# A change to a kernel

A Trainium2 kernel in raw Bass. Each change is traced through the code before it is run; then its result is given, and at the end why.

## The inputs

From the reference program:

~~~python
D_MODEL = 1024
BATCH = 1
SEQ = 512
DEPTH = 2
MIX_W = 768
XATT_HEADS = 4
XATT_DH = 64
XATT_W = XATT_HEADS * XATT_DH
MEM_LEN = 256
CONV_K = 3
ML_HEADS = 6
ML_DH = MIX_W // ML_HEADS
CHUNK = 128
D_IN_CONV = 3 * MIX_W + XATT_W
D_IN_MLSTM = 4 * MIX_W + 2 * ML_HEADS + XATT_W
N_CONV = (DEPTH + 1) // 2
N_MLSTM = DEPTH // 2
N_EXPERTS = 32
N_GROUPS = 8
EXPERTS_PER_GROUP = N_EXPERTS // N_GROUPS
TOP_K = 2
D_FF = 512
MOE_BLOCK = 128
ALPHA = (2.0 * DEPTH) ** 0.25
BETA = (8.0 * DEPTH) ** -0.25
LN_EPS = 1e-5
kernel_name = "hybrid_conv_mlstm_xattn_moe_deepnorm"
_drawn_inputs = setup_inputs
def setup_inputs(seed: int = 0) -> dict:
    key = jax.random.key(seed)
    ks = jax.random.split(key, 20)
    f32 = jnp.float32
    nrm = lambda k, s, sc: jax.random.normal(k, s, f32) * sc
    gate_i = nrm(ks[5], (N_MLSTM, ML_HEADS), 0.1)
    gate_f = jax.random.uniform(ks[6], (N_MLSTM, ML_HEADS), f32, 3.0, 6.0)
    return {
        "x": nrm(ks[0], (BATCH, SEQ, D_MODEL), 1.0),
        "mem": nrm(ks[1], (BATCH, MEM_LEN, D_MODEL), 1.0),
        "conv_w_in": nrm(ks[2], (N_CONV, D_MODEL, D_IN_CONV), D_MODEL ** -0.5),
        "conv_w": nrm(ks[3], (N_CONV, CONV_K, MIX_W), CONV_K ** -0.5),
        "mlstm_w_in": nrm(ks[4], (N_MLSTM, D_MODEL, D_IN_MLSTM), D_MODEL ** -0.5),
        "mlstm_gate_b": jnp.concatenate([gate_i, gate_f], axis=-1),
        "mlstm_norm_g": 1.0 + nrm(ks[7], (N_MLSTM, MIX_W), 0.02),
        "w_kv_mem": nrm(ks[8], (DEPTH, D_MODEL, 2 * XATT_W), D_MODEL ** -0.5),
        "w_out": nrm(ks[9], (DEPTH, MIX_W + XATT_W, D_MODEL), (MIX_W + XATT_W) ** -0.5 * BETA),
        "ln1_g": 1.0 + nrm(ks[10], (DEPTH, D_MODEL), 0.02),
        "ln1_b": nrm(ks[11], (DEPTH, D_MODEL), 0.02),
        "ln2_g": 1.0 + nrm(ks[12], (DEPTH, D_MODEL), 0.02),
        "ln2_b": nrm(ks[13], (DEPTH, D_MODEL), 0.02),
        "router_w": nrm(ks[14], (D_MODEL, N_EXPERTS), D_MODEL ** -0.5),
        "router_b": nrm(ks[15], (N_EXPERTS,), 0.01),
        "w_gate": nrm(ks[16], (DEPTH, N_EXPERTS, D_MODEL, D_FF), D_MODEL ** -0.5),
        "w_up": nrm(ks[17], (DEPTH, N_EXPERTS, D_MODEL, D_FF), D_MODEL ** -0.5),
        "w_down": nrm(ks[18], (DEPTH, N_EXPERTS, D_FF, D_MODEL), D_FF ** -0.5 * BETA),
    }
def setup_inputs(seed=0):
    import zlib
    import numpy as np
    out = dict(_drawn_inputs(seed))
    spreads = {}
    factors = {'mlstm_norm_g': 3.743}
    for name, (base, spread) in spreads.items():
        noise = np.random.default_rng([zlib.crc32(name.encode()), seed]).standard_normal(out[name].shape)
        drawn = base * np.exp(spread * noise) if base else spread * noise
        out[name] = __import__('jax').numpy.asarray(drawn.astype(out[name].dtype))
    for name, factor in factors.items():
        out[name] = (out[name] * factor).astype(out[name].dtype)
    return out
~~~

## The kernel

This version passes the check below. Parts that the changes do not touch are left out, as marked.

~~~python
import concourse.bass as bass
from concourse import mybir
from contextlib import ExitStack
F32 = mybir.dt.float32
F32R = mybir.dt.float32r
BF16 = mybir.dt.bfloat16
I32 = mybir.dt.int32
U32 = mybir.dt.uint32
ALU = mybir.AluOpType
ACT = mybir.ActivationFunctionType
AX = mybir.AxisListType
P = 128
D_MODEL = 1024
SEQ = 512
# ... lines 15 to 20 left out
ML_HEADS = 6
ML_DH = MIX_W // ML_HEADS
# ... lines 23 to 30 left out
TT = SEQ // P
KT = D_MODEL // P
# ... lines 33 to 47 left out
class Chain:
# ... lines 49 to 52 left out
    def then(self, ins):
        ins.then_inc(self.sem, 1)
        self.n += 1
        self.eng.wait_ge(self.sem, self.n)
def build_trunk(nc, x, xT_in, memT_in, conv_slabs, conv_qm, mlstm_w_in, smalls, w_kv_mem, w_out,
                ln1_g, ln1_b, ln2_g, ln2_b, w_pack, out):
    ctx = ExitStack()
    with ctx:
# ... lines 61 to 63 left out
        def sem(name, at=ctx):
# ... lines 65 to 80 left out
        before = sb("before", [P, P], BF16)
# ... lines 82 to 109 left out
        bank = [ctx.enter_context(nc.psum_tensor(f"bank{i}", [P, 512], F32)) for i in range(8)]
# ... lines 111 to 144 left out
        class Attention:
# ... lines 146 to 154 left out
            def pe(self, pe, step, p):
                rows = [slice(64 * j, 64 * j + 64) for j in range(2)]
                if step == "S":
                    if p:
                        pe.wait_ge(self.copied, 4 * p)
                    for t in range(TT):
                        for j in range(2):
                            last = nc.tensor.matmul(self.scores(j, t), self.qmT[rows[j], p, t * P:(t + 1) * P],
                                                    self.kT[rows[j], p, :], start=True, stop=True)
                    last.then_inc(self.scored, 1)
                elif step == "T":
# ... lines 166 to 172 left out
                else:
# ... lines 174 to 176 left out
                    for m in range(MT):
                        for j in range(2):
                            h = 2 * p + j
                            last = nc.tensor.matmul(bank[5][rows[j], :], self.v[:, m, 64 * h:64 * h + 64],
                                                    self.probsT[:, 2 * j + m, :], start=(m == 0), stop=(m == MT - 1))
                    last.then_inc(self.valued, 1)
            def dve(self, dve, step, p):
                if step == "S":
# ... lines 185 to 201 left out
                elif step == "T":
# ... lines 203 to 211 left out
            def act(self, act, step, p):
                if step != "S":
# ... lines 214 to 233 left out
        def conv_blocks(ph, pad, onehot, ln_rows):
            s = lambda n: sem(n, ph)
            slab = [R0[:, i * 3072:(i + 1) * 3072].rearrange("p (j k n) -> p j k n", j=3, k=KT) for i in range(2)]
            w_half = [halves_at(f"w_half{i}", [P, KT, P], ring_at + 4 * (6144 + 2048 * i), ring_at + 4 * (7168 + 2048 * i))
# ... lines 238 to 344 left out
            def conv_pe(pe):
                pe.wait_ge(const_ready, 1)
                n = 0
                for st in script:
# ... lines 349 to 353 left out
                    else:
# ... lines 355 to 363 left out
                        for k in range(KT):
# ... lines 365 to 373 left out
                            else:
                                (w_hi, w_lo), (x_hi, x_lo) = w_half[i % 3], x_half
                                for w, xh in ((w_hi, x_hi), (w_hi, x_lo), (w_lo, x_hi)):
                                    last = nc.tensor.matmul(o[:, :], w[:, k, :], xh[:, k, :],
                                                            start=(k == 0 and w is w_hi and xh is x_hi),
                                                            stop=(k == KT - 1 and w is w_lo))
                        last.then_inc(projected, 1)
                        n += 1
            def conv_act(act):
                n = 0
                for st in split_script:
                    kind = st[0]
                    if kind == "W":
                        raw = raw_weights(act, st[1])
                        place_free(act, st[1])
                        nc.scalar.copy(w_half[st[1] % 3][0][:, :, :], raw).then_inc(w_hi_ready, 1)
# ... lines 390 to 417 left out
            def conv_dve(dve):
# ... lines 419 to 422 left out
                for st in split_script:
                    kind = st[0]
                    if kind == "W":
                        raw, (hi, lo) = raw_weights(dve, st[1]), w_half[st[1] % 3]
# ... lines 427 to 429 left out
                        k = st[1]
                        dve.wait_ge(x_hi_ready, k + 1)
                        nc.vector.tensor_tensor(x_half[1][:, k, :], x_raw[:, k, :], x_half[0][:, k, :],
                                                ALU.subtract).then_inc(x_ready, 1)
                    elif kind == "O":
                        k = st[1]
                        dve.wait_ge(out_hi, k + 1)
                        nc.vector.tensor_tensor(w_out_half[0][1][:, k, :], w_out_raw[0][:, k, :],
                                                w_out_half[0][0][:, k, :], ALU.subtract)
                    elif kind in ("S", "T", "V"):
                        att.dve(dve, kind, st[1])
                    elif kind in ("xin", "bg"):
                        if st == ("xin", 0):
                            dve.wait_ge(in_small, 16)
                        dve.wait_ge(projected, n + 1)
                        f, o = st[1], bank[2 + n % UB]
                        ub, cb = u[:, f % 2, :], cv[:, f % 2, :]
                        if kind == "xin":
                            evacuated(dve, n - 1)
                            ins = nc.vector.tensor_tensor(ub[:, 2:SEQ + 2], cgate[:, f % 2, :], o[:, :], ALU.mult)
                            ins.then_inc(by_dve, 1)
                            dve.wait_ge(by_dve, 2 * f + 1)
                            then(nc.vector.tensor_scalar(cb, ub[:, 0:SEQ], conv_taps[:, 0, f:f + 1], None, ALU.mult))
                            for j in (1, 2):
                                then(nc.vector.scalar_tensor_tensor(cb, ub[:, j:SEQ + j], conv_taps[:, j, f:f + 1],
                                                                    cb, ALU.mult, ALU.add))
                        else:
                            nc.vector.tensor_tensor(headsT[:, f, :], cb, o[:, :], ALU.mult).then_inc(by_dve, 1)
                            dve.wait_ge(by_dve, 2 * f + 2)
                    if kind in [z[0] for z in units]:
                        n += 1
            def products_done(eng):
                eng.wait_ge(projected, len(units))
            def all_read(eng):
                evacuated(eng, len(units) - 1)
                evacuated(eng, len(units) - 2)
                evacuated(eng, len(units) - 3)
            def heads_valued(eng):
                eng.wait_ge(att.valued, 2)
            def head_ready(eng, k):
                if k < 6:
                    eng.wait_ge(by_dve, 2 * k + 2)
                else:
                    eng.wait_ge(att.out, k - 5)
            def taps_done(eng):
                eng.wait_ge(by_dve, 12)
            return conv_sp, conv_pool, conv_pe, conv_act, conv_dve, dict(
                products_done=products_done, all_read=all_read, heads_valued=heads_valued, head_ready=head_ready, taps_done=taps_done)
        def route_memory(l, at):
            names = (("score", TT, N_EXPERTS), ("both", TT, N_EXPERTS), ("total", TT, 1),
                     ("local", TT, PER_GROUP), ("rest", TT, PER_GROUP))
            mem_l = {n: sb(f"{n}_{l}", [P, *dims], at=at) for n, *dims in names}
            mem_l["onehot"] = sb(f"onehot_{l}", [P, TT, N_GROUPS, SLOTS], BF16, at=at)
            mem_l["taken"] = sb(f"taken_{l}", [P, TT, N_EXPERTS + N_GROUPS], BF16, at=at)
            mem_l["gate_parts"] = sb(f"gate_parts_{l}", [P, TT, 3, PER_GROUP], BF16, at=at)
            return mem_l
        def gates_of_picks(mem_l, ready):
            V, then = nc.vector, dve_chain.then
            score, taken, both, total, local, rest, parts = (mem_l[n] for n in (
                "score", "taken", "both", "total", "local", "rest", "gate_parts"))
            then(V.tensor_tensor(both[:, :, :], score[:, :, :], taken[:, :, 0:N_EXPERTS], ALU.mult))
            then(V.tensor_reduce(total[:, :, :], both[:, :, :], AX.X, ALU.add))
            then(V.reciprocal(total[:, :, :], total[:, :, :]))
            then(V.tensor_tensor(gate_of_expert[:, :, :], both[:, :, :], total[:, :, :].broadcast_to([P, TT, N_EXPERTS]), ALU.mult))
            then(V.tensor_reduce(local[:, :, :], gate_of_expert[:, :, :].rearrange("p t (g j) -> p t j g", j=PER_GROUP),
                                 AX.X, ALU.add))
            then(V.tensor_copy(parts[:, :, 0, :], local[:, :, :]))
            then(V.tensor_tensor(rest[:, :, :], local[:, :, :], parts[:, :, 0, :], ALU.subtract))
            then(V.tensor_copy(parts[:, :, 1, :], rest[:, :, :]))
            V.tensor_tensor(parts[:, :, 2, :], rest[:, :, :], parts[:, :, 1, :], ALU.subtract).then_inc(ready, 1)
        def out_blocks(l, ph, mem_l, pad, ln_rows, conv, xgT0, ln2_rows, xturned, xcopied, stored, indexed):
            s = lambda n: sem(f"p1_{n}_{l}", ph)
            score, taken, onehot = mem_l["score"], mem_l["taken"], mem_l["onehot"]
            own = lambda n, *d: sb(f"{n}_{l}", [P, *d], at=ph)
            ln_g, ln_b = ln_rows[:, 0:D_MODEL], ln_rows[:, D_MODEL:2 * D_MODEL]
            gw, shares, logit = own("gw", 2, KT, N_EXPERTS), own("shares", 2, N_EXPERTS), own("logit", N_EXPERTS)
            sel, rank, best = own("sel", N_EXPERTS), own("rank", N_EXPERTS), own("best", N_EXPERTS)
            lead = own("lead", N_GROUPS, PER_GROUP, PER_GROUP)
            spare = own("spare", 1)
            gsum, gfirst, top = own("gsum", N_GROUPS), own("gfirst", N_GROUPS), own("top", 2)
            slot1, idx_f, most = own("slot1", TT, N_GROUPS), own("idx_f", N_GROUPS), own("most", 3)
            turned_x = [pad[:, 1024 * i:1024 * (i + 1)].rearrange("p (k s) -> p k s", k=KT) for i in range(2)]
            first_rows = pad[:, 2048:2560].rearrange("p (t j r) -> p t j r", t=TT, j=2)
            hi_ready, lo_ready, hi1_ready, lo1_ready = s("hi"), s("lo"), s("hi1"), s("lo1")
            gw_ready, gw_summed, gw_read = s("gw_ready"), s("gw_summed"), s("gw_read")
            in_ln, a_done, b_done, half_summed, summed = s("in_ln"), s("a"), s("b"), s("half_summed"), s("summed")
            turned, copied, routed, scaled_logit, scored = s("turned"), s("copied"), s("routed"), s("logit"), s("scored")
            var_ready, std_ready, inv_ready, normed = s("var"), s("std"), s("inv"), s("normed")
            chosen, counted, first_marked, marked, coded = s("chosen"), s("counted"), s("first"), s("marked"), s("coded")
            CODE_BANK, FIRST_BANK, T_BANK, GW_BANK = bank[1], bank[2:4], bank[6:8], bank[6]
            CODES, PICKED, POS_AT = 2 + PER_GROUP, N_EXPERTS + N_GROUPS, 256
            w_raw, w_half = w_out_raw, w_out_half
            h_half = halves_at(f"heads_half_{l}", [P, KT, SEQ], xT_at, place_at(8))
            logits_of = lambda t: bank[t % 2][:, 0:N_EXPERTS]
            pos_of = lambda t: bank[t % 2][:, POS_AT:POS_AT + PICKED]
            totals = CODE_BANK[:, POS_AT:POS_AT + PICKED]
            def out_sp(sp):
                if conv:
                    conv["taps_done"](sp)
                for row, dst in ((ln1_g, ln_g), (ln1_b, ln_b)):
                    sp.dma_start(dst[:, :], row[l].unsqueeze(0).broadcast_to([P, D_MODEL])).then_inc(in_ln, 16)
                if conv:
                    conv["products_done"](sp)
                    conv["heads_valued"](sp)
                for n in range(EARLY[l], 4):
                    load_unit(sp, l, n)
                sp.wait_ge(a_done, TT)
                for n in (4, 5):
                    load_unit(sp, l, n)
                for t in range(TT - 1):
                    sp.wait_ge(normed, t + 1)
                    sp.dma_start(x1_dram[l].rearrange("(t p h) d -> p t (h d)", t=TT, h=2)[:, t, :],
                                 x_sb[:, t, :]).then_inc(stored, 16)
                sp.wait_ge(b_done, TT)
                for n in (6, 7, 8):
                    load_unit(sp, l, n)
            def out_pe(pe):
                def project(o, n, t, k):
                    (w_hi, w_lo), (h_hi, h_lo) = ((a[:, k, :] for a in w_half[n]), (a[:, k, t * P:(t + 1) * P] for a in h_half))
# ... lines 549 to 554 stand in the diff
                    for k in ks:
                        if t == 0:
                            pe.wait_ge(lo1_ready, k + 1)
                        last = project(bank[4 + t % 2], 1, t, k)
                    if ks[-1] == KT - 1:
                        last.then_inc(b_done, 1)
                def turn(t, b):
                    if b == 0:
                        pe.wait_ge(half_summed, t + 1)
                    else:
                        pe.wait_ge(summed, t + 1)
                    if t == 0 and b == 0:
                        pe.wait_ge(gw_read, 1)
                    if t:
                        pe.wait_ge(copied, 2 * t - 1 + b)
                    for j in range(4):
                        k = 4 * b + j
                        last = nc.tensor.transpose(T_BANK[b][:, j * P:(j + 1) * P], x_sb[:, t, k * P:(k + 1) * P], ident[:, :])
                    last.then_inc(turned, 1)
                def route(t, b):
                    pe.wait_ge(copied, 2 * t + b + 1)
                    if b == 0 and t < 2:
                        pe.wait_ge(half_summed, t + 1)
                    elif b == 0:
                        pe.wait_ge(first_marked, t - 1)
                    for k in range(4 * b, 4 * b + 4):
                        last = nc.tensor.matmul(logits_of(t), turned_x[t % 2][:, k, :],
                                                gw[:, 0, k, :], start=(k == 0), stop=(k == KT - 1))
                    if b:
                        last.then_inc(routed, 1)
                def count(t):
                    pe.wait_ge(chosen, t + 1)
                    for q in range(t + 1):
                        last = nc.tensor.matmul(pos_of(t), before[:, :] if q == t else ones_bf[:, :],
                                                taken[:, q, :], start=(q == 0), stop=(q == t))
                    last.then_inc(counted, 1)
                def clear_first(h):
                    pe.wait_ge(half_summed, 3 + h)
                    nc.tensor.matmul(FIRST_BANK[h][:, :], ones_bf[:, :], zero_bf[:, :].broadcast_to([P, 512]), start=True, stop=False)
                def pick_first(t, h):
                    pe.wait_ge(first_marked, t + 1)
                    pe.wait_ge(normed, t + 1)
                    for c in range(4):
                        at = 512 * h + c * P
                        last = nc.tensor.matmul(FIRST_BANK[h][:, c * P:(c + 1) * P], x_sb[:, t, at:at + P],
                                                first_rows[:, t, :, :].rearrange("p j r -> p (j r)"),
                                                start=False, stop=(t == TT - 1 and c == 3))
                    if t == TT - 1:
# ... lines 603 to 614 stand in the diff
                second(0, range(0, 4))
                turn(0, 0)
                second(0, range(4, KT))
                for t in range(1, TT):
                    second(t, range(0, 2))
                    if t >= 2:
                        count(t - 2)
                    turn(t - 1, 1)
                    turn(t, 0)
                    second(t, range(2, 4))
                    route(t - 1, 0)
                    route(t - 1, 1)
                    second(t, range(4, 6))
                    if t == TT - 1:
                        route(t, 0)
                    second(t, range(6, KT))
                count(TT - 2)
                for h in range(2):
                    clear_first(h)
                turn(TT - 1, 1)
                pick_first(0, 0)
                route(TT - 1, 1)
                pick_first(0, 1)
                for t in (1, 2):
                    for h in range(2):
                        pick_first(t, h)
                count(TT - 1)
                for h in range(2):
                    pick_first(TT - 1, h)
            def code_rows(pe):
                for t in range(TT):
                    pe.wait_ge(marked, t + 1)
                    for g in range(N_GROUPS):
                        at = (g * TT + t) * CODES
                        last = nc.tensor.matmul(CODE_BANK[:, at:at + CODES], onehot[:, t, g, :], slot_code[:, t, :],
                                                start=True, stop=True)
                for q in range(TT):
                    last = nc.tensor.matmul(totals, ones_bf[:, :], taken[:, q, :], start=(q == 0), stop=(q == TT - 1))
                last.then_inc(coded, 1)
            def out_act(act):
                def turned_in(t, b):
                    act.wait_ge(turned, 2 * t + b + 1)
                    if t >= 2:
                        act.wait_ge(routed, t - 1)
                    nc.scalar.copy(turned_x[t % 2][:, 4 * b:4 * b + 4, :],
                                   T_BANK[b][:, :].rearrange("p (k s) -> p k s", k=4)).then_inc(copied, 1)
                def sqrt_next():
                    nc.scalar.activation(spare[:, :], eps_col[:, :], ACT.Sqrt)
                def squash(t):
                    act.wait_ge(scaled_logit, t + 1)
                    nc.scalar.activation(score[:, t, :], logit[:, :], ACT.Sigmoid).then_inc(scored, 1)
                act.wait_ge(in_w_out[l], 16)
                if conv:
                    conv["products_done"](act)
                for k in range(KT):
                    if conv:
                        conv["head_ready"](act, k)
                    else:
                        nc.scalar.copy(w_half[0][0][:, k, :], w_raw[0][:, k, :])
                    nc.scalar.copy(h_half[0][:, k, :], headsT[:, k, :]).then_inc(hi_ready, 1)
                for k in range(KT):
                    nc.scalar.copy(w_half[1][0][:, k, :], w_raw[1][:, k, :]).then_inc(hi1_ready, 1)
                sqrt_next()
                turned_in(0, 0)
                for t in range(TT):
                    turned_in(t, 1)
                    if t < TT - 1:
                        turned_in(t + 1, 0)
                    std_of_tile(act, t, var_ready, std_ready)
                    squash(t)
                    if t < TT - 1:
                        sqrt_next()
                for h in range(2):
                    act.wait_ge(xturned, h + 1)
                    if h == 0:
                        act.wait_ge(b_done, TT)
                    nc.scalar.copy(xgT0[:, 4 * h:4 * h + 4, :],
                                   FIRST_BANK[h][:, :].rearrange("p (c r) -> p c r", c=4)).then_inc(xcopied, 1)
                act.wait_ge(normed, TT)
                act.dma_start(x1_dram[l].rearrange("(t p h) d -> p t (h d)", t=TT, h=2)[:, TT - 1, :],
                              x_sb[:, TT - 1, :]).then_inc(stored, 16)
            def out_dve(dve):
# ... lines 697 to 756 left out
                for k in range(KT):
                    dve.wait_ge(hi_ready, k + 1)
                    if not conv:
                        V.tensor_tensor(w_half[0][1][:, k, :], w_raw[0][:, k, :], w_half[0][0][:, k, :], ALU.subtract)
                    V.tensor_tensor(h_half[1][:, k, :], headsT[:, k, :], h_half[0][:, k, :], ALU.subtract).then_inc(lo_ready, 1)
                for k in range(KT):
                    dve.wait_ge(hi1_ready, k + 1)
                    V.tensor_tensor(w_half[1][1][:, k, :], w_raw[1][:, k, :], w_half[1][0][:, k, :],
# ... lines 765 to 771 left out
                for t in range(TT):
                    dve.wait_ge(a_done, t + 1)
# ... lines 774 to 823 left out
        def expert_phase(l, mem_l):
# ... lines 825 to 827 left out
            with ph:
# ... lines 829 to 872 left out
                with nc.Block() as block:
# ... lines 874 to 937 left out
                    def _(pe):
# ... lines 939 to 1001 left out
                        def combine(e):
# ... lines 1003 to 1009 left out
                            for n in range(2):
                                rows = slice(64 * n, 64 * n + 64)
                                last = nc.tensor.matmul(ACC[n][:, :], gateT[e // 2 % 2][rows, e % 2, :], y[e % 2][rows, :],
# ... lines 1013 to 1125 left out
                    def _(dve):
# ... lines 1127 to 1138 left out
                        def mark_gates(q):
                            g, h = q // 2, slice(2 * (q % 2), 2 * (q % 2) + 2)
# ... lines 1141 to 1228 left out
        def later_blocks(l, ph, x1_rows, to_rows, ln_g, ln_b, scattered):
# ... lines 1230 to 1250 left out
            def turns(eng, step, begin=None, before=None, after=None):
                top = eng.value_load(most_rows[0:1, 0:1], min_val=0, max_val=SEQ)
                with eng.If(top > BLK):
                    if before:
                        before()
                    with eng.Fori(0, SEQ // BLK) as b:
                        with eng.If(top > b * BLK):
                            if begin:
                                begin(b)
                            with eng.Fori(0, N_EXPERTS) as e:
                                step(e, b * N_EXPERTS + e, b)
# ... lines 1262 to 1269 left out
            def later_sp(sp):
# ... lines 1271 to 1275 left out
                def step(e, n, b):
# ... lines 1277 to 1284 left out
                turns(sp, step, before=before, after=after)
            def later_pool(pool):
                def step(e, n, b):
# ... lines 1288 to 1293 left out
                turns(pool, step)
            def later_pe(pe):
# ... lines 1296 to 1298 left out
                def step(e, n, b):
# ... lines 1300 to 1346 left out
                turns(pe, step, before=before)
            def later_act(act):
                def step(e, n, b):
# ... lines 1350 to 1354 left out
                turns(act, step, after=after)
            def later_dve(dve):
# ... lines 1357 to 1366 left out
                def step(e, n, b):
# ... lines 1368 to 1415 left out
                turns(dve, step, begin, before, after)
            return later_sp, later_pool, later_pe, later_act, later_dve
        def mlstm_phase():
# ... lines 1419 to 1421 left out
            with ph:
                s = lambda n: sem("p4_" + n, ph)
                w_half = w1_half
# ... lines 1425 to 1448 left out
                w_hi_ready, w_lo_ready = s("w_hi"), s("w_lo")
# ... lines 1450 to 1505 left out
                with nc.Block() as block:
# ... lines 1507 to 1521 left out
                    def _(pe):
                        x_hi, x_lo = x2_half
                        i = m = 0
                        for kind, n in script:
# ... lines 1526 to 1543 left out
                            if kind != "wide":
                                bank_free(pe, m)
                                cols_of = 32 + ML_HEADS if kind == "gates" else P
                                hi, lo = (a[:, :].rearrange("p (k n) -> p k n", k=KT) for a in w_half[i % 4])
# ... lines 1548 to 1554 left out
                            else:
                                hi, lo = (a[:, :].rearrange("p (k n) -> p k n", k=2) for a in w_half[i % 4])
# ... lines 1557 to 1560 left out
                                for t in range(TT):
                                    if n % 4 == 0:
                                        bank_free(pe, m + t)
                                    z = slice(t * P, (t + 1) * P)
# ... lines 1565 to 1578 left out
                    def _(act):
                        act_chain.bind(act)
                        then = act_chain.then
                        def take_out(m):
# ... lines 1583 to 1587 left out
                            elif what != "v":
                                o = bank[b]
                                act.wait_ge(projected, ended(m))
                                if what == "qm":
                                    ins = nc.scalar.copy(qmT[:, n, :], o[:, :])
                                elif what == "q":
                                    ins = nc.scalar.copy(qT[:, n, :], o[:, :])
                                elif what == "k":
                                    ins = nc.scalar.mul(kT[:, n, :], o[:, :], ML_DH ** -0.5)
                                else:
                                    nc.scalar.copy(v_aug[:, n, 4:6, 0:ML_DH], o[:, 0:256].rearrange("p (h d) -> p h d", h=2))
                                    ins = nc.scalar.activation(ogate[:, n, 0:256], o[:, 256:512], ACT.Sigmoid)
                                ins.then_inc(by_act, 1)
                        def gate_rows():
                            act.wait_ge(m_ready, 1)
                            for c in range(N_CHUNKS):
                                z = slice(c * P, (c + 1) * P)
# ... lines 1605 to 1610 left out
                        for st in split_script:
# ... lines 1612 to 1618 left out
                            elif kind == "W":
# ... lines 1620 to 1623 left out
                                for part, of in raw:
                                    last = nc.scalar.copy(of(w_half[i % 4][0]), part)
# ... lines 1626 to 1631 left out
                    def _(dve):
# ... lines 1633 to 1636 left out
                        for st in split_script:
# ... lines 1638 to 1645 left out
                            elif kind == "W":
                                i = st[1]
                                raw, (hi, lo) = raw_weights(dve, i), w_half[i % 4]
# ... lines 1649 to 1652 left out
                            elif kind == "gates":
# ... lines 1654 to 1658 left out
                                ins = V.tensor_scalar(log_f, o[32:32 + ML_HEADS, :], gate_bias[32:32 + ML_HEADS, :], None, ALU.add)
                                ins.then_inc(by_dve, 1)
# ... lines 1661 to 1666 left out
                                for c in range(N_CHUNKS):
                                    z = slice(c * P, (c + 1) * P)
                                    then(V.tensor_tensor_scan(b_row[:, z], t_row[:, z], log_f[:, z], 0.0, ALU.mult, ALU.add))
                                then(V.tensor_tensor(in_gate, in_gate, b_row, ALU.subtract))
                                for c in range(N_CHUNKS):
                                    z = slice(c * P, (c + 1) * P)
                                    at_last = slice((c + 1) * P - 1, (c + 1) * P)
# ... lines 1674 to 1693 left out
        def cell_phase(ph, locals_of):
# ... lines 1695 to 1703 left out
            w_hi, w_lo, o_done, o_out = s("w_hi"), s("w_lo"), s("o_done"), s("o_out")
# ... lines 1705 to 1712 left out
            with nc.Block() as block:
# ... lines 1714 to 1718 left out
                def _(pe):
                    x_hi, x_lo = x2_half
                    o_steps = [(c, k) for c in range(N_CHUNKS) for k in range(KT)]
                    def open_gates(n):
                        for _ in range(n):
# ... lines 1724 to 1726 left out
                            if c == 0 and k == 6:
                                pe.wait_ge(w_lo, 1)
                            hi, lo = (by_2(a)[:, k % 2, :] for a in o_half[k // 2])
                            z = slice(c * P, (c + 1) * P)
# ... lines 1731 to 1735 left out
                    def front(c, fill):
                        z = slice(c * P, (c + 1) * P)
# ... lines 1738 to 1810 left out
                def _(act):
# ... lines 1812 to 1824 left out
                    nc.scalar.copy(by_2(o_half[3][0]), last_raw).then_inc(w_hi, 1)
# ... lines 1826 to 1836 left out
                def _(dve):
# ... lines 1838 to 1916 left out
                    dve.wait_ge(w_hi, 1)
                    V.tensor_tensor(by_2(o_half[3][1]), last_raw, by_2(o_half[3][0]), ALU.subtract).then_inc(w_lo, 1)
# ... lines 1919 to 1966 left out
        at = 320 + DEPTH * KT * i
# ... lines 1968 to 1987 left out
~~~

## The check

Each version is built for the chip and then run in the instruction-level simulator with its race detector on. The run must end, and the outputs must be finite and agree with the reference within bounds. A version can fail by a data race, a semaphore race, a deadlock, NaN or inf, wrong values, a read of memory that it has not written, or a refusal by the build. The simulator fills memory that was never written with NaN and refuses most reads of bytes that still belong to an earlier tile. The race detector takes semaphore waits and drains, with what follows from them, as order. Queue order serves between TensorE's matmuls and transposes, except in the row-tile case below; on another engine it does not order a compute instruction's write after an earlier compute instruction's read, whatever the distance. It also counts as data races, when nothing orders them, two engines on one PSUM bank and 32-partition quadrant, reads included; two matmuls from different row tiles of one tiling mode into one bank and quadrant; and two Pool instructions in which different Q7 cores both read or both write the same 16 partitions, the cores being counted from each operand's start partition. A wait on an engine's compute instruction covers its earlier compute instructions. Most reads of SBUF or PSUM bytes last written under another tensor's name are refused, padding included.

## Change 1, to the kernel above

~~~diff
--- before.py
+++ after.py
@@ -549,6 +549,12 @@
                     for i, (a, b) in enumerate(((h_hi, w_hi), (h_lo, w_hi), (h_hi, w_lo))):
                         last = nc.tensor.matmul(o[:, :], a, b, start=(k == 0 and i == 0), stop=(k == KT - 1 and i == 2))
                     return last
+                def half_product(step, i, r):
+                    (k, t), rows = step, slice(64 * r, 64 * r + 64)
+                    (w_hi, w_lo), (h_hi, h_lo) = ((a[rows, k, :] for a in w_half[0]), (a[rows, k, t * P:(t + 1) * P] for a in h_half))
+                    a, b = ((h_hi, w_hi), (h_lo, w_hi), (h_hi, w_lo))[i]
+                    return nc.tensor.matmul(bank[t][:, :], a, b, start=(k == 0 and i == 0 and r == 0),
+                                            stop=(k == KT - 1 and i == 2 and r == 1))
                 def second(t, ks):
                     if ks[0] == 0 and t >= 2:
                         pe.wait_ge(summed, t - 1)
@@ -603,12 +609,17 @@
                         last.then_inc(xturned, 1)
                 if conv:
                     conv["all_read"](pe)
-                for k in range(KT):
-                    pe.wait_ge(lo_ready, k + 1)
-                    for t in range(TT):
-                        last = project(bank[t], 0, t, k)
-                        if k == KT - 1:
-                            last.then_inc(a_done, 1)
+                steps = [(k, t) for k in range(KT) for t in range(TT)]
+                for j in range(len(steps) + 1):
+                    if j < len(steps) and steps[j][1] == 0:
+                        pe.wait_ge(lo_ready, steps[j][0] + 1)
+                    for i in range(3):
+                        if j < len(steps):
+                            half_product(steps[j], i, 0)
+                        if j:
+                            last = half_product(steps[j - 1], i, 1)
+                    if j and steps[j - 1][0] == KT - 1:
+                        last.then_inc(a_done, 1)
                 pe.wait_ge(gw_ready, 1)
                 nc.tensor.matmul(GW_BANK[:, :], ones_f[:, :], gw[:, :, :, :].rearrange("p m k e -> p (m k e)"),
                                  start=True, stop=True).then_inc(gw_summed, 1)
~~~

### Trace

1. The diff, hunk by hunk.
- Hunk 1 adds `half_product(step, i, r)`: one matmul over partitions `64*r` to `64*r+64` of `h_half` and `w_half[0]`, output `bank[t][:, :]`, with new `start` and `stop` conditions. `project` stays, for `second`.
- Hunk 2 replaces the k/t loop of `out_pe` by a loop j = 0..32 over 32 `steps`. It touches `bank[0..3]`, the wait on `lo_ready` and the increment of `a_done`. The r = 1 halves lag the r = 0 halves by one step.

2. Operands. For k fixed, `a[rows, k, t*P:(t+1)*P]` is [64, 128] and `a[rows, k, :]` of `w_half[0]` is [64, 512], the width that `project` sends into a [128, 512] bank. Both operands start at partition 0 for r = 0 and at 64 for r = 1. The Trainium skill, "TensorE: Matmul & The Clock Gate", states that the row position of a tile follows the operands' start partition, at 0, 32, 64 or 96, and that matmuls in different row groups run concurrently, starting a few nanoseconds apart. So r = 0 and r = 1 are two row tiles of one 64-row mode, both legal. The output is 128 partitions by 512 fp32, one bank, all four quadrants. No new memory is taken and the bytes read are the ones `project` read, under the same names.

3. The loop by hand, with `steps[j] = (j // 4, j % 4)` and `TT = 4`. A is row tile 0, B is row tile 64.
- j = 0: wait `lo_ready >= 1`; A to bank 0 three times (i = 0, 1, 2).
- j = 1: A bank 1, B bank 0, three times in alternation.
- j = 2: A bank 2, B bank 1, three times.
- j = 3: A bank 3, B bank 2, three times.
- j = 4: step (1, 0), wait `lo_ready >= 2`; A bank 0, B bank 3, three times.
- j = 17: step (4, 1); A bank 1, B of step (4, 0) bank 0.
- j = 31: A of (7, 3) bank 3, B of (7, 2) bank 2.
- j = 32: B of (7, 3) bank 3 three times.

4. Is every read covered by `lo_ready`? The wait stands at j = 4k with value k + 1, for k = 0..7, up to 8. `out_dve` increments `lo_ready` once per k on the `h_half[1][:, k, :]` subtraction, after `dve.wait_ge(hi_ready, k + 1)`, 8 in all. The lagging B matmuls at j = 4k read k - 1, which the wait at j = 4(k - 1) already covered. The waits and their values are those of the removed loop, and `conv["all_read"](pe)` still precedes the loop.

5. Are the accumulation flags right? Bank t gets `start=True` once, at k = 0, i = 0, r = 0, which is j = t, its first matmul. The B matmuls for (0, t) come at j = t + 1 without `start`. The Trainium skill, "PSUM — Partial Sum Buffer", states that a first matmul clears the written-bits of only its own bank, and that later ones add where the bit is set. The A matmul sets bits over all 512 columns and four quadrants, so all 47 later matmuls add. `stop=True` falls on (7, t), i = 2, r = 1, the last of the 48 for that bank. The sum over partitions 0..63 plus that over 64..127 equals the full contraction, so in issue order the values match up to fp32 rounding order.

6. Does `a_done` count as before? The condition `steps[j - 1][0] == KT - 1` holds for j - 1 = 28..31, so j = 29..32: four increments, t = 0..3 in order, each on the i = 2 B matmul of bank t. `dve.wait_ge(a_done, t + 1)` and `sp.wait_ge(a_done, TT)` get 1..4. At j = 29 `last` is the final instruction of the trip and the last write of bank 0. A wait on an engine's compute instruction covers its earlier compute instructions, so the A halves are covered too. No wait becomes ambiguous or unsatisfiable. At j = 0 `last` is not used, since `if j and ...` is false.

7. Do two row tiles write one bank with nothing between them? Inside one trip A and B target banks j % 4 and (j - 1) % 4, which differ. Across trips the picture changes. Issue order at the start is: A0 A0 A0 | A1 B0 A1 B0 A1 B0 | A2 B1 ... with the digit naming the bank. The third A matmul into bank 0 (j = 0, i = 2) is followed by one A matmul into bank 1 and then the B matmul into bank 0 (j = 1, i = 0). Which line orders that B write after that A write?
- The only wait in the loop is `pe.wait_ge(lo_ready, ...)`, at j = 0, 4, 8, ...; j = 1 has `steps[1][1] == 1`, so no wait at all.
- No A matmul carries an increment; `then_inc` appears only on B matmuls at j = 29..32, and TensorE never waits on `a_done` in the loop.
- No drain is issued.
What remains is queue order with one matmul in between. The same PSUM page warns that different row tiles cannot access one bank at once, that software has to synchronise them, and that two such writes into one bank and quadrant were measured to raise the collision error. The check states that queue order serves between TensorE instructions except across row tiles, and counts two matmuls from different row tiles of one tiling mode into one bank and quadrant as a data race. Both writes cover `bank[0][:, :]`, all quadrants, both in the 64-row mode. The pair is unordered.

8. Does the lag help elsewhere? At j = 2 the first B into bank 1 follows the last A into bank 1 with B0 and A2 between them; again only queue distance. At j = 4 the A matmul into bank 0 follows the B writes of j = 1; the `lo_ready >= 2` wait there is met by a VectorE increment that depends on `hi_ready`, not on any of these matmuls, so it carries no order from them. Every bank has such pairs for every k.

9. The printed two-tile matmuls of the passing code differ in kind. In `combine`, tile n writes `ACC[n]`, a separate tensor per row tile. In the attention value step, `bank[5][rows[j], :]` splits output partitions, so the quadrants are disjoint. The banks behind `self.scores(j, t)` are left out. None of the printed cases accumulates two row tiles into one bank and quadrant.

10. Neighbours after the loop: the `gw` matmul writes bank 6, and `second` writes banks 4 and 5 with full 128-row operands; neither touches banks 0..3. `route` reuses banks 0 and 1 after `pe.wait_ge(half_summed, t + 1)`, unchanged; the lines that increment `half_summed` are left out.

11. Weighing. Shapes, flags, `lo_ready` and `a_done` close, so a build refusal, a deadlock or wrong sums have no support in the printed lines. The one fault is the unsynchronised pair of row tiles on one bank, present on every schedule, first at j = 1, i = 0 of layer 0's output projection: the B write into bank 0 against the A writes of j = 0. The remaining doubt is whether the detector lets an intervening matmul separate the two; the check's wording gives no such allowance. The forecast is a data race on PSUM bank 0.

Verdict before the run: it fails with a data race (chance of passing: 17 in 100).

### Result

The version failed with a data race.

~~~text
PsumBankConflict: PSUM bank conflict (core 0): PE WRITE(bank0) and the earlier PE WRITE(bank0) both use PSUM bank 0, partitions 0-31, and nothing orders them: the earlier instruction is PE instruction #571 and engine PE is only synchronized with PE instructions through #568. PSUM collision: two Tensor Engine matmuls from different row tiles (stationary operands at SBUF partitions 0 and 64, tiling mode 64x128) write the same PSUM bank quadrant (partitions 0-127 and 0-127) without ordering. The PE array runs different row tiles of one tiling mode concurrently; on trn2 this is NRT error 1004 (PSUM_COLLISION) at 4 or more fp32 columns per matmul and silently wrong sums at 1-2 columns.
Prior Instruction I-1190 :  PE Matmult out=[dt.float32@bank0_set:[[512, 128], [1, 512]]] in=[dt.float32r@w_out_half0_lo_60_set:[[4096, 64], [1, 512]], dt.float32r@heads_half_0_hi_71_set:[[4096, 64], [1, 128]]] start_tensor_calc=False stop_tensor_calc=False tile_size=(64, 128) tile_position=(0, 0) 
Current Instruction I-1192 :  PE Matmult out=[dt.float32@bank0_set:[[512, 128], [1, 512]]] in=[dt.float32r@w_out_half0_hi_59_set+262144:[[4096, 64], [1, 512]], dt.float32r@heads_half_0_hi_71_set+262144:[[4096, 64], [1, 128]]] start_tensor_calc=False stop_tensor_calc=False tile_size=(64, 128) tile_position=(64, 0) 
~~~

## Trying a fix

Step 7 found this: #571, I-1190, is its third A write of bank 0 (`w_lo`, position (0, 0)); I-1192 is trip 1's first B write (64, 0). PE is synchronized only through #568. Each trip must wait for the preceding A group; step 8's later pairs need it too.

~~~diff
--- before.py
+++ after.py
@@ -514,4 +514,5 @@
             gw_ready, gw_summed, gw_read = s("gw_ready"), s("gw_summed"), s("gw_read")
             in_ln, a_done, b_done, half_summed, summed = s("in_ln"), s("a"), s("b"), s("half_summed"), s("summed")
+            halved = s("halved")
             turned, copied, routed, scaled_logit, scored = s("turned"), s("copied"), s("routed"), s("logit"), s("scored")
             var_ready, std_ready, inv_ready, normed = s("var"), s("std"), s("inv"), s("normed")
@@ -614,7 +615,11 @@
                     if j < len(steps) and steps[j][1] == 0:
                         pe.wait_ge(lo_ready, steps[j][0] + 1)
+                    if j:
+                        pe.wait_ge(halved, j)
                     for i in range(3):
                         if j < len(steps):
-                            half_product(steps[j], i, 0)
+                            ahead = half_product(steps[j], i, 0)
+                            if i == 2:
+                                ahead.then_inc(halved, 1)
                         if j:
                             last = half_product(steps[j - 1], i, 1)
~~~

Trip j waits for j completed A groups, so B of step j - 1 follows its A group. That wait also covers the B writes of trip j - 3 before A returns to the bank. The 32 increments meet waits up to 32, and `a_done` keeps its own instruction. Within a trip the banks still differ. The remaining risk is one more semaphore per layer, whose allocator is left out, or a hidden later fault. Chance of passing: 89 in 100.

The patched version passed the check.

The run confirms that the `halved` waits order the switches between row tiles in both directions; the patched version was not run on a chip. It cures the fault, and the rest of the change stays. "Each trip must wait for the preceding A group" is too wide: trip 0 has none, and in later trips only the B matmuls need it. The first A matmul of trips 1 to 31 is held too; from trip 4 on it must follow the B writes of trip j - 3, which the wait of trip j - 1 already covers.

## Why change 1 failed

The rule is that different row tiles of one tiling mode run concurrently, so queue order does not separate their writes to one bank and quadrant. The message states it, and the Trainium skill, "PSUM — Partial Sum Buffer", agrees. These matmuls write 512 columns, so a chip is exposed too (not run). The removed `project` loop used all 128 rows, where queue order sufficed.

The trace in hindsight. Step 7 decided it and named the pair that was reported. The result settles step 11's doubt: one intervening matmul does not separate the two writes. The message confirms the operand shapes of step 2.

Step 8's reverse pair at j = 4 was not reached in the failing run. In the patched version the wait `pe.wait_ge(halved, j)` covers it, because the A matmul counted for trip 3 comes after the B writes of trip 1 in the queue.

Step 9's "a separate tensor per row tile" rested on the left-out definition of `ACC`, and step 10 on the left-out increments of `half_summed`. Step 10's `half_summed` wait guards `route` only for t = 0 and 1; for t = 2 and 3 the code waits on `first_marked`. None of this bore on the outcome.

To carry over. When matmuls from different row tiles of one tiling mode write one PSUM bank and quadrant, check that every switch between tiles there, in either direction, is ordered by a drain or by a semaphore wait that covers the other tile's last matmul. Staggering the tiles in the TensorE queue gives no order.
